# A change to a kernel

A Trainium2 kernel in raw Bass. Each change is traced through the code before it is run; then its result is given, and at the end why.

## The inputs

From the reference program:

~~~python
D_MODEL = 1024
BATCH = 1
SEQ = 512
DEPTH = 1
DEC_BATCH = 1
DEC_SEQ = 512
PAST_LEN = 128
MEM_LEN = 256
MLA_HEADS = 8
QK_NOPE_DIM = 64
QK_ROPE_DIM = 32
V_HEAD_DIM = 64
Q_LORA_RANK = 384
KV_LORA_RANK = 256
MLA_WIDTH = MLA_HEADS * V_HEAD_DIM
FNET_GROUPS = 4
FNET_GROUP_DIM = 128
FNET_WIDTH = FNET_GROUPS * FNET_GROUP_DIM
MIX_WIDTH = MLA_WIDTH + FNET_WIDTH
IN_WIDTH = Q_LORA_RANK + KV_LORA_RANK + QK_ROPE_DIM + FNET_WIDTH
XATTN_HEADS = 4
XATTN_HEAD_DIM = D_MODEL // XATTN_HEADS
D_FF = -(-8 * D_MODEL // (3 * 256)) * 256
ROPE_BASE = 10000.0
Q_BLOCK = 128
NORM_EPS = 1e-6
kernel_name = "hymba_mla_fnet_memory_encoder"
_drawn_inputs = setup_inputs
def setup_inputs(seed: int = 0) -> dict:
    key = jax.random.key(seed)
    ks = jax.random.split(key, 24)
    f32 = jnp.float32
    def w(k, shape, fan_in):
        return jax.random.normal(k, shape, f32) * (fan_in ** -0.5)
    def gain(k, shape):
        return 1.0 + 0.01 * jax.random.normal(k, shape, f32)
    L = DEPTH
    return {
        "x_prompt": jax.random.normal(ks[0], (BATCH, SEQ, D_MODEL), f32),
        "x_sample": jax.random.normal(ks[1], (DEC_BATCH, DEC_SEQ, D_MODEL), f32),
        "mem_prompt": jax.random.normal(ks[2], (BATCH, MEM_LEN, D_MODEL), f32),
        "mem_sample": jax.random.normal(ks[3], (DEC_BATCH, MEM_LEN, D_MODEL), f32),
        "ln_mix_g": gain(ks[4], (L, D_MODEL)),
        "w_in": w(ks[5], (L, D_MODEL, IN_WIDTH), D_MODEL),
        "q_norm_g": gain(ks[6], (L, Q_LORA_RANK)),
        "w_uq": w(ks[7], (L, Q_LORA_RANK, MLA_HEADS * (QK_NOPE_DIM + QK_ROPE_DIM)), Q_LORA_RANK),
        "kv_norm_g": gain(ks[8], (L, KV_LORA_RANK)),
        "w_ukv": w(ks[9], (L, KV_LORA_RANK, MLA_HEADS * (QK_NOPE_DIM + V_HEAD_DIM)), KV_LORA_RANK),
        "w_fnet": w(ks[10], (L, FNET_GROUPS, FNET_GROUP_DIM, FNET_GROUP_DIM), FNET_GROUP_DIM),
        "w_out": w(ks[11], (L, MIX_WIDTH, D_MODEL), MIX_WIDTH),
        "ln_x_g": gain(ks[12], (L, D_MODEL)),
        "mem_norm_g": gain(ks[13], (L, D_MODEL)),
        "w_xq": w(ks[14], (L, D_MODEL, D_MODEL), D_MODEL),
        "w_xkv": w(ks[15], (L, D_MODEL, 2 * D_MODEL), D_MODEL),
        "w_xo": w(ks[16], (L, D_MODEL, D_MODEL), D_MODEL),
        "ln_ffn_g": gain(ks[17], (L, D_MODEL)),
        "w_gate_up": w(ks[18], (L, D_MODEL, 2 * D_FF), D_MODEL),
        "w_down": w(ks[19], (L, D_FF, D_MODEL), D_FF),
        "final_norm_g": gain(ks[20], (D_MODEL,)),
    }
def setup_inputs(seed=0):
    import zlib
    import numpy as np
    out = dict(_drawn_inputs(seed))
    spreads = {}
    factors = {'ln_mix_g': 8.0,
     'q_norm_g': 8.0,
     'kv_norm_g': 8.0,
     'ln_x_g': 8.0,
     'mem_norm_g': 8.0,
     'ln_ffn_g': 8.0,
     'final_norm_g': 5.908}
    for name, (base, spread) in spreads.items():
        noise = np.random.default_rng([zlib.crc32(name.encode()), seed]).standard_normal(out[name].shape)
        drawn = base * np.exp(spread * noise) if base else spread * noise
        out[name] = __import__('jax').numpy.asarray(drawn.astype(out[name].dtype))
    for name, factor in factors.items():
        out[name] = (out[name] * factor).astype(out[name].dtype)
    return out
~~~

## The kernel

This version passes the check below. Parts that the changes do not touch are left out, as marked.

~~~python
from contextlib import ExitStack
import numpy as np
import concourse.bass as bass
from concourse import mybir
F32 = mybir.dt.float32
F32R = mybir.dt.float32r
ALU = mybir.AluOpType
ACT = mybir.ActivationFunctionType
AX = mybir.AxisListType
ds = bass.ds
P = 128
BANK = 512
BANKS = 8
RING = 6
EPS = 1e-6
class Count:
    def __init__(self, sem, per, bias=0):
        self.sem, self.per, self.bias = sem, per, bias
    def at(self, g, n):
        return self.bias + g * self.per + n
def constant_tables(seq, rope_dim, rope_base, gdim):
# ... lines 22 to 31 left out
    norm = 1.0 / np.sqrt(seq * gdim)
    dft = np.stack([np.cos(theta) * norm, -np.sin(theta) * norm], axis=1).reshape(P, -1).astype(f)
    c = np.arange(gdim)
# ... lines 35 to 41 stand in the diff
    QR, KR = w_uq.shape[0], w_ukv.shape[0]
    FG, FD = w_fnet.shape[0], w_fnet.shape[1]
    FW = FG * FD
    ROPE = w_in.shape[1] - QR - KR - FW
    HALF = ROPE // 2
    HEADS = 8
    DQ = w_uq.shape[1] // HEADS
# ... lines 49 to 51 left out
    XH = 4
    XD = D // XH
    FF = w_down.shape[0]
    T = S // P
    MT = M // P
    KD = D // P
    ZW = QR + KR + ROPE
    ZP = ZW // 2
    CQ, CK = QR // P, KR // P
# ... lines 61 to 65 left out
    assert (T, FG, DV, ROOT, KD) == (4, 4, 64, T, 8) and DKV == P and FD == P and CHUNKS % 2 == 1
    OUT_ROWS = [(k + PAIRS) % KD for k in range(KD)]
# ... lines 68 to 74 stand in the diff
             ("q0", T, (w_uq, CQ, 0, QP)),
             ("kv0", T, (w_ukv, CK, 0, BANK)), ("kv1", T, (w_ukv, CK, BANK, BANK)),
             ("q1", T, (w_uq, CQ, QP, QP)),
# ... lines 78 to 84 left out
    for name, count, product in order:
        TEN[name] = tenancies
# ... lines 87 to 95 left out
    NW = len(tiles)
# ... lines 97 to 117 left out
    with ctx:
        nc_base = (nc.sbuf_base + 63) // 64 * 64
        K = 1024
        def at(name, kb, shape, dt=F32):
            return nc.alloc_sbuf_tensor_at(name, shape, dt, offset=nc_base + int(kb * K))
        def sem(name):
            return ctx.enter_context(nc.semaphore(name))
        x_res = at("x_res", 0, [P, G * T, D])
        w_hi = at("w_hi", 32, [P, RING, BANK], F32R)
        w_lo = at("w_lo", 44, [P, RING, BANK], F32R)
        w_raw = at("w_raw", 56, [P, RING, BANK])
        ident = at("ident", 68, [P, P])
        rope = at("rope", 68.5, [P, 2, T, HALF])
        stats = at("stats", 69, [P, 128])
        dft_hi = at("dft_hi", 70, [P, 2, 4, P], F32R)
        dft_lo = at("dft_lo", 74, [P, 2, 4, P], F32R)
        cw_hi = at("cw_hi", 78, [P, FG, 2, P], F32R)
        cw_lo = at("cw_lo", 82, [P, FG, 2, P], F32R)
        act_hi = at("act_hi", 86, [P, KD, S], F32R)
        act_lo = at("act_lo", 102, [P, KD, S], F32R)
        R = 118
        dft_raw = at("dft_raw", R + 77, [P, 2, 4, P])
        chan_raw = at("chan_raw", R + 81, [P, 2, P])
        fnet_raw = at("fnet_raw", R + 82, [P, FG, P])
# ... lines 142 to 147 stand in the diff
        v_hi = at("v_hi", R + 16, [P, FG, S], F32R)
        v_lo = at("v_lo", R + 24, [P, FG, S], F32R)
        f_hi = at("f_hi", R + 32, [P, FG, 4, 2, P], F32R)
# ... lines 151 to 187 left out
        xpt_hi = at("xpt_hi", R + 72, [P, 2, MT, S], F32R)
        xpt_lo = at("xpt_lo", R + 80, [P, 2, MT, S], F32R)
# ... lines 190 to 208 left out
        y_gain = at("y_gain", 174, [P, D])
        ps = ctx.enter_context(nc.psum_tensor("ps", [P, BANKS, BANK], F32))
        mean_sq = stats[:, 0:8]
# ... lines 212 to 217 stand in the diff
        rowinv = stats[:, 56:64]
        half_sq = stats[:, 64:68]
        raw_full = [Count(sem(f"raw_full{s}"), NW // RING * 16) for s in range(RING)]
        w_hi_done = Count(sem("w_hi_done"), NW)
        w_ready = Count(sem("w_ready"), NW, RING)
        w_used = Count(sem("w_used"), NW - len(pass_end))
        psum_full = Count(sem("psum_full"), tenancies, 8)
        psum_free = Count(sem("psum_free"), tenancies, 1)
        const_in = sem("const_in")
        chan_in = sem("chan_in")
        const_mid = sem("const_mid")
        cw_full = sem("cw_full")
        cw_hi_done = sem("cw_hi_done")
        const_ready = sem("const_ready")
        dft_ready = sem("dft_ready")
        x_in = [sem(f"x_in{t}") for t in range(T)]
        x1_in = sem("x1_in")
        ident_in = sem("ident_in")
        gain_n_in = sem("gain_n_in")
        cgain_in = sem("cgain_in")
        mem_in = sem("mem_in")
        xgain_in = sem("xgain_in")
        ffn_gain_in = sem("ffn_gain_in")
# ... lines 241 to 247 stand in the diff
        v_ready = Count(sem("v_ready"), FG)
        u_even = Count(sem("u_even"), FG)
        o1_copied = Count(sem("o1_copied"), FG)
        fodd_hi = Count(sem("fodd_hi"), FG)
        f_ready = Count(sem("f_ready"), FG)
# ... lines 253 to 322 left out
        x22_gained = sem("x22_gained")
        half_eps = sem("half_eps")
# ... lines 325 to 340 stand in the diff
            n += count
        hi_done.per = n
        scale = float(DQ) ** -0.5
        xscale = float(XD) ** -0.5
        def wait_tile_used(eng, g, w):
            if w in pass_end:
                eng.wait_ge(psum_full.sem, psum_full.at(g, pass_end[w]))
            else:
                eng.wait_ge(w_used.sem, w_used.at(g, w + 1 - sum(e < w for e in pass_end)))
        NORM3 = 0
# ... lines 351 to 392 left out
        XS_BANK = [(TEN["xo0"] + i) % BANKS for i in range(4)]
        XT_BANK = [(TEN["xo0"] + i) % BANKS for i in (4, 5)]
        XO_BANK = [(TEN["xo0"] + i) % BANKS for i in (6, 7)]
        QK_BANK = (0, 7)
        S_BANK = (5, 6, 1, 2)
        TV_BANK = 3
        assert S_BANK[1] == S_BANK[0] + 1 and S_BANK[3] == S_BANK[2] + 1
# ... lines 400 to 428 stand in the diff
                    sp.dma_start(m_tok[:, t, :], mem[g, t * P:(t + 1) * P, :]).then_inc(mem_in, 16)
                sp.dma_start(m_gain[:], mem_norm_g.partition_broadcast(P)).then_inc(mem_in, 16)
                sp.dma_start(x_gain[:], ln_x_g.partition_broadcast(P)).then_inc(xgain_in, 16)
# ... lines 432 to 438 stand in the diff
            def first_tile(v):
                q, p = VISITS[v]
# ... lines 441 to 530 left out
        def _(pool):
            pool.sem_inc(w_ready.sem, w_ready.bias)
            pool.sem_inc(y_ready.sem, y_ready.bias)
            def sub(out, whole, hi):
                return nc.gpsimd.tensor_tensor(out, whole, hi.bitcast(F32), ALU.subtract)
            def weight_lo(g, w):
# ... lines 537 to 539 left out
                sub(w_lo[:, s, 0:n], w_raw[:, s, 0:n], w_hi[:, s, 0:n]).then_inc(w_ready.sem, 1)
            def weights_lo(g, name, start=0, stop=None):
                nk = next(p[1] for m, _, p in order if m == name)
# ... lines 543 to 550 stand in the diff
                pool.wait_ge(fodd_hi.sem, fodd_hi.at(g, c + 1))
                sub(f_lo[:, c, 2:4].rearrange("p k r c -> p (k r) c"), f_odd[:, c % 2],
                    f_hi[:, c, 2:4].rearrange("p k r c -> p (k r) c")).then_inc(f_ready.sem, 1)
            def rotate_key(g):
                pool.wait_ge(psum_free.sem, psum_free.at(g, TEN["z1"] + T))
# ... lines 556 to 575 left out
            def head_out(g, h, pair, j, staging):
# ... lines 577 to 582 left out
                sub(act_lo[o, pair, :], y_sum[o, :], act_hi[o, pair, :]).then_inc(y_ready.sem, 1)
                pool.wait_ge(y_ready.sem, y_ready.at(g, h + 1))
            for g in range(G):
# ... lines 586 to 591 stand in the diff
                    weights_lo(g, f"z{i}", 6, 8)
# ... lines 593 to 595 left out
                pool.wait_ge(psum_free.sem, psum_free.at(g, TEN["kv0"] + T))
# ... lines 597 to 677 left out
        def _(act):
            def copy(out, in_):
                return nc.scalar.activation(out, in_, ACT.Copy)
# ... lines 681 to 683 left out
            def weight_hi(g, w):
                n = tiles[w % NW].shape[1]
                s = w % RING
                act.wait_ge(raw_full[s].sem, raw_full[s].at(g, (w // RING + 1) * 16))
                copy(w_hi[:, s, 0:n], w_raw[:, s, 0:n]).then_inc(w_hi_done.sem, 1)
            def weights_hi(g, name, start=0, stop=None):
                nk = next(p[1] for m, _, p in order if m == name)
                for w in range(W[name] + start, W[name] + (nk if stop is None else stop)):
                    wait_tile_used(act, g, w)
                    weight_hi(g, w + RING)
            def square(g, n, src, junk, col, width):
                if n is not None:
                    act.wait_ge(squares.sem, squares.at(g, n))
                return nc.scalar.activation(junk, src, ACT.Square, scale=float(width) ** -0.5,
                                            accum_out=mean_sq[:, col:col + 1]).then_inc(squares.sem, 1)
            def root(g, n, start, cols):
                act.wait_ge(squares.sem, squares.at(g, n))
                nc.scalar.activation(std[:, start:start + cols], mean_sq[:, start:start + cols], ACT.Sqrt,
                                     bias=eps[:, 0:1]).then_inc(stds.sem, 1)
            def hi_out(g, ten, out, in_):
                act.wait_ge(psum_full.sem, psum_full.at(g, ten + 1))
                copy(out, in_).then_inc(hi_done.sem, 1)
            def bank(ten, n=BANK):
                return ps[:, ten % BANKS, 0:n]
# ... lines 708 to 743 left out
            def head_slot(g, h, slot, pair, first=False, scores=True, qk=True):
# ... lines 745 to 756 left out
                if scores:
# ... lines 758 to 780 stand in the diff
                    weights_hi(g, "z0", c, c + 1)
                def fourier_in(c):
                    ten = FA[c]
                    hi_out(g, ten, f_hi[:, c, 0:2].rearrange("p k r c -> p (k r c)"), bank(ten))
                    act.wait_ge(psum_free.sem, psum_free.at(g, ten + 2))
# ... lines 786 to 852 left out
                def x_exp(h):
                    act.wait_ge(xnegated.sem, xnegated.at(g, h + 1))
                    for t in range(T):
                        c = (h % 2) * T + t
                        nc.scalar.activation(xprob[:, h % 2, t, :],
                                             ps[:, XS_BANK[h % 2 * 2 + t // 2], (t % 2) * M:(t % 2 + 1) * M], ACT.Exp,
                                             bias=negmax[:, c:c + 1], scale=xscale,
# ... lines 860 to 867 stand in the diff
                        copy(act_hi[:, 2 * h + d, :], ps[:, XO_BANK[d], :]).then_inc(xo_hi.sem, 1)
                weights_hi(g, "xq1", 0, 4)
# ... lines 870 to 882 left out
                for t in range(T):
                    weights_hi(g, "xo0", t, t + 1)
# ... lines 885 to 891 stand in the diff
                copy(h_hi[p][:, k, :], ps[:, NORM3 + f, :]).then_inc(hi_done.sem, 1)
            for f in range(4):
                first_hi(f)
            act.wait_ge(psum_free.sem, psum_free.at(G, 0))
# ... lines 896 to 1036 left out
        def _(dve):
# ... lines 1038 to 1041 left out
            def sub(out, whole, hi):
                return nc.vector.tensor_tensor(out, whole, hi.bitcast(F32), ALU.subtract)
            def bank(ten, n=BANK):
                return ps[:, ten % BANKS, 0:n]
            def tile4(ten):
                return bank(ten).rearrange("p (a b) -> p a b", b=P)
            def lo_out(g, n, ten, out, in_, hi):
                dve.wait_ge(hi_done.sem, hi_done.at(g, n + 1))
                sub(out, in_, hi).then_inc(psum_free.sem, 1)
            def invert(g, batch, cols, start=0):
                dve.wait_ge(stds.sem, stds.at(g, batch + 1))
                nc.vector.reciprocal(rstd[:, start:start + cols], std[:, start:start + cols]).then_inc(rstds.sem, 1)
                dve.wait_ge(rstds.sem, rstds.at(g, batch + 1))
            def normed(out, src, col, gain):
                return nc.vector.scalar_tensor_tensor(out=out, in0=src, scalar=rstd[:, col:col + 1], in1=gain,
                                                      op0=ALU.mult, op1=ALU.mult)
            def transposed_lo(g, name, t, dst_hi, dst_lo):
                for j in range(2):
# ... lines 1060 to 1073 stand in the diff
                    sub(lo[0:DQ, slot, :], ps[0:DQ, QK_BANK[j], :], hi[0:DQ, slot, :]).then_inc(qk_free.sem, 1)
            def head_max(g, h, slot, half):
# ... lines 1076 to 1136 left out
            def add_to_x(g, name, half):
                for t in range(T):
# ... lines 1139 to 1141 left out
                    nc.vector.tensor_tensor(o, bank(ten), o, ALU.add).then_inc(psum_free.sem, 1)
            for g in range(G):
                def norm_x(g, t, dst, gain, ten_used):
# ... lines 1145 to 1160 stand in the diff
                    ten = FA[c]
                    o = (slice(None), c, slice(0, 2))
                    dve.wait_ge(hi_done.sem, hi_done.at(g, HI["chan01"] + c + 1))
                    sub(f_lo[o].rearrange("p k r c -> p (k r c)"), bank(ten),
                        f_hi[o].rearrange("p k r c -> p (k r c)")).then_inc(psum_free.sem, 1)
# ... lines 1166 to 1181 left out
                for i in range(2):
                    fourier_in(2 * i)
                    fourier_in(2 * i + 1)
# ... lines 1185 to 1191 stand in the diff
                invert(g, 0, 2 * T)
                for t in range(T):
                    a, b = z[:, t, 0:QR], z[:, t, QR:QR + KR]
                    normed(a, a, t, c_gain[:, 0:QR]).then_inc(c_normed.sem, 1)
                    normed(b, b, T + t, c_gain[:, QR:QR + KR]).then_inc(c_normed.sem, 1)
# ... lines 1197 to 1232 left out
                        lo_out(g, HI["mem"] + 2 * t + j, ten, mt_lo[o], tile4(ten), mt_hi[o])
# ... lines 1234 to 1264 left out
                def x_normalise(h):
# ... lines 1266 to 1269 left out
                    for t in range(T):
                        c = (h % 2) * T + t
                        nc.vector.tensor_scalar(xprob[:, h % 2, t, :], xprob[:, h % 2, t, :], rowinv[:, c:c + 1],
# ... lines 1273 to 1280 stand in the diff
                        sub(act_lo[:, 2 * h + d, :], ps[:, XO_BANK[d], :], act_hi[:, 2 * h + d, :]).then_inc(xo_free.sem, 1)
                x_scores(0)
# ... lines 1283 to 1287 left out
                for h in range(XH):
                    if h + 2 < XH:
                        x_scores(h + 2)
                    if h + 1 < XH:
                        x_prob_t(h + 1)
# ... lines 1293 to 1304 stand in the diff
                    dve.wait_ge(w_ready.sem, w_ready.at(G, 4))
                else:
                    dve.wait_ge(w_ready.sem, w_ready.at(G, max(AT[q - 1, p] for p in SUM_OF) + 1))
# ... lines 1308 to 1501 left out
        def _(pe):
# ... lines 1503 to 1509 left out
            def bank(ten, n=BANK):
                return ps[:, ten % BANKS, 0:n]
            def claim(g, ten):
                pe.wait_ge(psum_free.sem, psum_free.at(g, max(ten - BANKS + 1, 0)))
            def by_tokens(g, name, s_hi, s_lo, count, rows=None, before=None, steps=None):
                nk, n = next((p[1], p[3]) for m, _, p in order if m == name)
                for k in steps or range(nk):
                    w = W[name] + k
                    s = w % RING
                    if before and k in before:
                        before[k]()
                    pe.wait_ge(w_ready.sem, w_ready.at(g, w + 1))
                    for t in range(count):
                        if k == 0:
                            claim(g, TEN[name] + t)
                        o = slice(t * P, (t + 1) * P)
                        r = rows[k] if rows else k
                        last = three(bank(TEN[name] + t, n), s_hi[:, r, o], s_lo[:, r, o], w_hi[:, s, 0:n],
                                     w_lo[:, s, 0:n], k == 0, k == nk - 1)
                        if k == nk - 1:
# ... lines 1530 to 1546 stand in the diff
                                     m_lo[:, k, 0:n], k == 0, k == KD - 1)
                        if k == KD - 1:
                            last.then_inc(psum_full.sem, 1)
                    if k < KD - 1:
                        last.then_inc(w_used.sem, 1)
            def transpose_tokens(g, ten0, h_count, src):
                pe.wait_ge(h_ready.sem, h_ready.at(g, h_count))
                for j in range(2):
                    claim(g, ten0 + j)
                    for i in range(4):
# ... lines 1557 to 1577 stand in the diff
                    pe.wait_ge(qk_free.sem, qk_free.at(g, 2 * h + j - 1))
                    for t in range(T):
                        last = nc.tensor.transpose(ps[0:DQ, QK_BANK[j], t * P:(t + 1) * P], src[:, t, :], ident[:])
                    last.then_inc(qk_full.sem, 1)
# ... lines 1582 to 1598 left out
            def head_values(g, h, slot):
                pe.wait_ge(vs_ready.sem, vs_ready.at(g, h + 1))
                for b in range(T):
                    pe.wait_ge(t_free.sem, t_free.at(g, 5 * h + max(b + 1, 3)))
                    out = ps[:, TV_BANK + (5 * slot + 4) % 2, :]
                    nc.tensor.matmul(out, v_st[:, slot, b, :], pt_hi[:, b, :], start=(b == 0), stop=False)
# ... lines 1605 to 1613 stand in the diff
                        claim(g, ten)
                        for i in range(2):
                            o = slice((2 * b + i) * P, (2 * b + i + 1) * P)
                            last = three(ps[:, ten % BANKS, i * 2 * P:(i + 1) * 2 * P], v_hi[:, c, o], v_lo[:, c, o],
                                         cw_hi[:, c].rearrange("p a d -> p (a d)"),
                                         cw_lo[:, c].rearrange("p a d -> p (a d)"), True, True)
                        last.then_inc(psum_full.sem, 1)
                def fourier_positions(c):
# ... lines 1622 to 1625 left out
                    pe.wait_ge(psum_free.sem, psum_free.at(g, FA[c] + 1))
                    for k in range(ROOT):
                        for a in range(2):
                            last = three(ps[:, ten % BANKS, K1[k] * P:(K1[k] + 1) * P], f_hi[:, c, k, a, :],
# ... lines 1630 to 1636 stand in the diff
                for c in range(FG):
                    fourier_positions(c)
                pe.wait_ge(c_normed.sem, c_normed.at(g, 2 * T))
                for f in range(CQ + CK):
                    claim(g, TEN["c"] + f)
                    for t in range(T):
                        last = nc.tensor.transpose(ps[:, (TEN["c"] + f) % BANKS, t * P:(t + 1) * P],
# ... lines 1644 to 1696 left out
                pe.wait_ge(psum_free.sem, psum_free.at(g, TEN["mem"] + 2 * MT))
# ... lines 1698 to 1706 left out
                def x_scores(h):
                    if h >= 2:
                        pe.wait_ge(xexps.sem, xexps.at(g, T * (h - 1)))
                    for p in range(2):
                        for t in range(2 * p, 2 * p + 2):
                            for d in range(2):
                                k = 2 * h + d
                                o = slice(t * P, (t + 1) * P)
                                last = three(ps[:, XS_BANK[h % 2 * 2 + p], (t % 2) * M:(t % 2 + 1) * M], qx_hi[:, k, o],
                                             qx_lo[:, k, o], kx_hi[:, k, :], kx_lo[:, k, :], d == 0, d == 1)
                        last.then_inc(xs_full.sem, 1)
                def x_prob_t(h):
                    pe.wait_ge(xprob_ready.sem, xprob_ready.at(g, T * h + T))
                    for b in range(MT):
# ... lines 1721 to 1733 stand in the diff
                        o = slice(h * XD + d * P, h * XD + (d + 1) * P)
                        for b in range(MT):
                            last = three(ps[:, XO_BANK[d], :], vx_hi[:, b, o], vx_lo[:, b, o], xpt_hi[:, h % 2, b, :],
                                         xpt_lo[:, h % 2, b, :], b == 0, b == MT - 1)
                        last.then_inc(xo_full.sem, 1)
# ... lines 1739 to 1750 left out
                pe.wait_ge(xexps.sem, xexps.at(g, T * XH))
                pe.wait_ge(xo_free.sem, xo_free.at(g, 2 * (XH - 1)))
                def heads_out():
# ... lines 1754 to 1760 stand in the diff
                             "P7": BANK_V, "P4": BANK_V}[p], :]
                pe.wait_ge(w_ready.sem, w_ready.at(G, v + 1))
                if p == "P1":
                    if q < AHEAD:
                        pe.wait_ge(psum_free.sem, psum_free.at(G, NORM3 + bank_x(q) + 1))
# ... lines 1766 to 1785 left out
                for k in range(4):
# ... lines 1787 to 1792 left out
                    last = three(out, w_hi[:, s, o], w_lo[:, s, o], h_hi[p][:, k, :], h_lo[p][:, k, :],
                                 k == 0 and p not in ("P2", "P4"), k == 3, p in ("P2", "P4"))
                last.then_inc(visit_done, 1)
            def second_group(f, bank):
                for t in range(T):
                    last = nc.tensor.transpose(ps[:, bank, t * P:(t + 1) * P],
                                               h3_tok[:, t, f * P:(f + 1) * P], ident[:])
# ... lines 1800 to 1806 stand in the diff
            product(5)
# ... lines 1808 to 1866 left out
                down_tile(len(DOWN) - 1, c, t)
# ... lines 1868 to 1880 stand in the diff
    arrays["final_norm_g"] = np.ascontiguousarray(np.asarray(inputs["final_norm_g"]))
# ... lines 1882 to 1889 left out
~~~

## The check

Each version is built for the chip and then run in the instruction-level simulator with its race detector on. The run must end, and the outputs must be finite and agree with the reference within bounds. A version can fail by a data race, a semaphore race, a deadlock, NaN or inf, wrong values, a read of memory that it has not written, or a refusal by the build. The simulator fills memory that was never written with NaN and refuses most reads of bytes that still belong to an earlier tile.

## Change 1, to the kernel above

~~~diff
--- before.py
+++ after.py
@@ -35,7 +35,7 @@
     phi = 2 * np.pi * ((c[:, None] * c[None, :]) % gdim) / gdim
     chan = np.concatenate([np.cos(phi), np.sin(phi)], axis=1).astype(f)
     return np.ascontiguousarray(np.concatenate([np.eye(P, dtype=f), cos, sin, dft, chan], axis=1))
-def build(nc, x, mem, tables, ln_pair, w_in, q_norm_g, w_uq, kv_norm_g, w_ukv, w_fnet, w_out, ln_x_g,
+def build(nc, x, x_t, mem, tables, ln_pair, ln_cols, w_in, q_norm_g, w_uq, kv_norm_g, w_ukv, w_fnet, w_out, ln_x_g,
           mem_norm_g, w_xq, w_xkv, w_xo, w_gate_up, w_down, final_norm_g, y):
     G, S, D = x.shape
     M = mem.shape[1]
@@ -68,7 +68,7 @@
     tiles, pass_end = [], {}
     W = {}
     TEN = {}
-    order = [("norm1", 2 * T, None), ("u", 4, (w_in, KD, ZW, BANK)),
+    order = [("u", 4, (w_in, KD, ZW, BANK)),
              ("chan01", 4, None), ("z0", T, (w_in, KD, 0, ZP)),
              ("chan23", 4, None), ("z1", T, (w_in, KD, ZP, ZP)),
              ("positions", FG, None), ("c", CQ + CK, None),
@@ -142,6 +142,8 @@
         junk1 = at("junk1", R + 0, [P, T, D])
         gain_n = at("gain_n", R + 32, [P, D])
         h_tok = at("h_tok", R + 40, [P, T, D])
+        xt_raw = at("xt_raw", R + 40, [P, KD, S])
+        rstd_row = at("rstd_row", R + 56, [P, S])
         c_junk = at("c_junk", R + 70, [P, QR])
         u_t = at("u_t", R + 0, [P, FG, S])
         v_f = at("v_f", R + 8, [P, FG, S])
@@ -212,6 +214,7 @@
         std = stats[:, 8:16]
         rstd = stats[:, 16:24]
         eps = stats[:, 24:25]
+        mix_gain = stats[:, 96:96 + KD]
         rowmax = stats[:, 32:40]
         negmax = stats[:, 40:48]
         rowsum = stats[:, 48:56]
@@ -241,7 +244,13 @@
         squares = Count(sem("squares"), 4 * T + MT, T)
         stds = Count(sem("stds"), 4, 1)
         rstds = Count(sem("rstds"), 4, 1)
-        h_ready = Count(sem("h_ready"), 2 * T + MT, T)
+        h_ready = Count(sem("h_ready"), T + MT)
+        cols_in = sem("cols_in")
+        xt_in = [sem(f"xt_in{r}") for r in range(4)]
+        xt_hi = Count(sem("xt_hi"), KD)
+        xt_lo = Count(sem("xt_lo"), KD)
+        row_full = sem("row_full")
+        row_copied = sem("row_copied")
         hi_done = Count(sem("hi_done"), 0)
         v_ready_f = Count(sem("v_ready_f"), FG)
         v_hi_done = Count(sem("v_hi_done"), FG)
@@ -325,16 +334,16 @@
         y22_ready = sem("y22_ready")
         out_ready = sem("out_ready")
         xs_full = Count(sem("xs_full"), 2 * XH)
-        xt_full = Count(sem("xt_full"), MT * XH)
-        xt_hi = Count(sem("xt_hi"), MT * XH)
-        xt_free = Count(sem("xt_free"), MT * XH)
+        xp_full = Count(sem("xp_full"), MT * XH)
+        xp_hi = Count(sem("xp_hi"), MT * XH)
+        xp_free = Count(sem("xp_free"), MT * XH)
         xo_full = Count(sem("xo_full"), 2 * XH)
         xo_hi = Count(sem("xo_hi"), 2 * XH)
         xo_free = Count(sem("xo_free"), 2 * XH)
         out_sent = sem("out_sent")
         HI = {}
         n = 0
-        for name, count in (("norm1", 2 * T), ("chan01", 2), ("chan23", 2), ("positions", FG), ("c", CQ + CK),
+        for name, count in (("chan01", 2), ("chan23", 2), ("positions", FG), ("c", CQ + CK),
                             ("mem", 2 * MT), ("xk0", 4), ("n2t0", 2), ("xk1", 4), ("n2t1", 2), ("xv0", MT),
                             ("n2t2", 2), ("n2t3", 2), ("xv1", MT), ("xq0", 4), ("xq1", 4)):
             HI[name] = n
@@ -400,29 +409,47 @@
         assert TEN["out0"] % BANKS == TEN["kv1"] % BANKS == TEN["xq0"] % BANKS == TEN["xo0"] % BANKS == 5
         LOOPED = (HEADS - 4) // 2
         CW_BANK = BANKS - 2
+        ROW_BANK = CW_BANK - 1
         K1 = [0, 2, 1, 3]
         block = ctx.enter_context(nc.Block())
         @block.sync
         def _(sp):
-            sp.dma_start(ident[:], tables[:, 0:P]).then_inc(ident_in, 16)
-            for t in range(T):
-                sp.dma_start(x_res[:, t, :], x[0, t * P:(t + 1) * P, :]).then_inc(x_in[t], 16)
-            sp.dma_start(gain_n[:], ln_pair[0].partition_broadcast(P)).then_inc(gain_n_in, 16)
+            def load_tile(g, w):
+                sp.wait_ge(w_ready.sem, w_ready.at(g, w - RING + 1))
+                src = tiles[w]
+                sp.dma_start(w_raw[:, w % RING, 0:src.shape[1]], src).then_inc(raw_full[w % RING].sem, 16)
+            def load_xt(g, k):
+                sp.dma_start(xt_raw[:, k, :], x_t[g, k * P:(k + 1) * P, :]).then_inc(xt_in[k % 4], 16)
+            def load_first_tile(w):
+                src = tiles[w]
+                sp.dma_start(w_raw[:, w % RING, 0:src.shape[1]], src).then_inc(raw_full[w % RING].sem, 16)
+            sp.dma_start(stats[:, 96:96 + KD], ln_cols[:, :]).then_inc(cols_in, 16)
+            for k in range(KD):
+                if k >= 4:
+                    sp.wait_ge(xt_in[k % 4], 16)
+                load_xt(0, k)
+                if k < RING:
+                    load_first_tile(k)
+                else:
+                    load_tile(0, k)
+                if 1 <= k <= T:
+                    t = k - 1
+                    sp.dma_start(x_res[:, t, :], x[0, t * P:(t + 1) * P, :]).then_inc(x_in[t], 16)
+                if k == 5:
+                    sp.dma_start(ident[:], tables[:, 0:P]).then_inc(ident_in, 16)
             c0 = P + 2 * T * HALF
             sp.dma_start(chan_raw[:].rearrange("p a c -> p (a c)"),
                          tables[:, c0 + 8 * P:c0 + 10 * P]).then_inc(chan_in, 16)
             sp.dma_start(fnet_raw[:], w_fnet.rearrange("g c d -> c g d")).then_inc(chan_in, 16)
+            for w in range(KD, KD + 4):
+                load_tile(0, w)
             sp.dma_start(dft_raw[:].rearrange("p a k n -> p (a k n)"), tables[:, c0:c0 + 8 * P]).then_inc(const_in, 16)
             sp.dma_start(rope[:].rearrange("p a t h -> p (a t h)"), tables[:, P:c0]).then_inc(const_in, 16)
-            def load_tile(g, w):
-                sp.wait_ge(w_ready.sem, w_ready.at(g, w - RING + 1))
-                src = tiles[w]
-                sp.dma_start(w_raw[:, w % RING, 0:src.shape[1]], src).then_inc(raw_full[w % RING].sem, 16)
             for g in range(G):
                 sp.wait_ge(psum_full.sem, psum_full.at(g, -2 * T + 1))
                 sp.dma_start(c_gain[:, 0:QR], q_norm_g.partition_broadcast(P)).then_inc(cgain_in, 16)
                 sp.dma_start(c_gain[:, QR:QR + KR], kv_norm_g.partition_broadcast(P)).then_inc(cgain_in, 16)
-                for w in range(W["out0"] + 2 * RING):
+                for w in range(KD + 4 if g == 0 else 0, W["out0"] + 2 * RING):
                     load_tile(g, w)
                 sp.wait_ge(y_ready.sem, y_ready.at(g, HEADS))
                 for t in range(MT):
@@ -432,7 +459,13 @@
                 for w in range(W["out0"] + 2 * RING, NW):
                     if w == W["xo0"] + RING:
                         sp.wait_ge(xs_full.sem, xs_full.at(g, 2 * XH))
-                        sp.dma_start(gain_n[:], ln_pair[g].partition_broadcast(P)).then_inc(gain_n_in, 16)
+                        if g == 0:
+                            for k in range(KD):
+                                if k >= 4:
+                                    sp.wait_ge(xt_in[k % 4], 16 * 3)
+                                load_xt(1, k)
+                        else:
+                            sp.dma_start(gain_n[:], ln_pair[1].partition_broadcast(P)).then_inc(gain_n_in, 16)
                     load_tile(g, w)
             sp.wait_ge(psum_full.sem, psum_full.at(G, -2 * T + 1))
             sp.dma_start(gain3[:], ln_pair[1].partition_broadcast(P)).then_inc(ffn_gain_in, 16)
@@ -543,8 +576,6 @@
                 for w in range(W[name] + start, W[name] + (nk if stop is None else stop)):
                     weight_lo(g, w + RING)
             pool.wait_ge(eps_set, 1)
-            pool.wait_ge(const_mid, 1)
-            sub(dft_lo[:], dft_raw[:], dft_hi[:]).then_inc(dft_ready, 1)
             for w in range(RING):
                 weight_lo(0, w)
             def odd_lo(g, c):
@@ -586,6 +617,9 @@
                 weights_lo(g, "u")
                 for i in range(2):
                     weights_lo(g, f"z{i}", 0, 4)
+                    if g == 0 and i == 0:
+                        pool.wait_ge(const_mid, 1)
+                        sub(dft_lo[:], dft_raw[:], dft_hi[:]).then_inc(dft_ready, 1)
                     odd_lo(g, 2 * i)
                     weights_lo(g, f"z{i}", 4, 6)
                     odd_lo(g, 2 * i + 1)
@@ -758,23 +792,41 @@
                     head_exp(g, h + 1, 1 - slot, (2, 3))
                     head_normalise(g, h + 1, 1 - slot)
                     head_value(g, h + 1, 1 - slot)
-            for t in range(T):
-                act.wait_ge(x_in[t], 16)
-                square(0, None, x_res[:, t, :], junk1[:, t, :], t, D)
-            root(0, 0, 0, T)
-            act.wait_ge(const_in, 2 * 16)
-            copy(dft_hi[:], dft_raw[:]).then_inc(const_mid, 1)
-            for w in range(RING):
-                weight_hi(0, w)
-            act.wait_ge(cw_full, 2)
-            for a in range(2):
-                copy(cw_hi[:, :, a, :], ps[:, CW_BANK + a, :].rearrange("p (g d) -> p g d", g=FG)).then_inc(cw_hi_done, 1)
+            def column_hi(g, k):
+                act.wait_ge(xt_in[k % 4], 16 * (2 * g + k // 4 + 1))
+                if g > 0:
+                    wait_tile_used(act, g - 1, W["xo1"] + k)
+                nc.scalar.activation(act_hi[:, k, :], xt_raw[:, k, :], ACT.Copy,
+                                     scale=mix_gain[:, k:k + 1]).then_inc(xt_hi.sem, 1)
+            act.wait_ge(cols_in, 16)
+            for k in range(RING):
+                column_hi(0, k)
+                weight_hi(0, k)
+                if 1 <= k <= T:
+                    t = k - 1
+                    act.wait_ge(x_in[t], 16)
+                    square(0, None, x_res[:, t, :], junk1[:, t, :], t, D)
+                if k == T:
+                    root(0, 0, 0, T)
+            for k in range(RING, KD):
+                column_hi(0, k)
+                weights_hi(0, "u", k - RING, k - RING + 1)
             for t in range(T):
                 act.dma_start(x_res[:, T + t, :], x[1, t * P:(t + 1) * P, :]).then_inc(x1_in, 16)
             for g in range(G):
-                for f in range(KD):
-                    hi_out(g, TEN["norm1"] + f, act_hi[:, f, :], bank(TEN["norm1"] + f))
-                weights_hi(g, "u")
+                if g == 0:
+                    weights_hi(g, "u", KD - RING, KD)
+                act.wait_ge(row_full, g + 1)
+                copy(rstd_row[:], ps[:, ROW_BANK, :]).then_inc(row_copied, 1)
+                if g == 0:
+                    act.wait_ge(cw_full, 2)
+                    for a in range(2):
+                        copy(cw_hi[:, :, a, :], ps[:, CW_BANK + a, :].rearrange("p (g d) -> p g d", g=FG)
+                             ).then_inc(cw_hi_done, 1)
+                    act.wait_ge(const_in, 2 * 16)
+                    copy(dft_hi[:], dft_raw[:]).then_inc(const_mid, 1)
+                else:
+                    weights_hi(g, "u")
                 for c in range(FG):
                     act.wait_ge(v_ready_f.sem, v_ready_f.at(g, c + 1))
                     copy(v_hi[:, c, :], v_f[:, c, :]).then_inc(v_hi_done.sem, 1)
@@ -860,8 +912,8 @@
                                              accum_out=rowsum[:, c:c + 1]).then_inc(xexps.sem, 1)
                 def x_prob_t(h):
                     for b in range(MT):
-                        act.wait_ge(xt_full.sem, xt_full.at(g, MT * h + b + 1))
-                        copy(xpt_hi[:, h % 2, b, :], ps[:, XT_BANK[b], :]).then_inc(xt_hi.sem, 1)
+                        act.wait_ge(xp_full.sem, xp_full.at(g, MT * h + b + 1))
+                        copy(xpt_hi[:, h % 2, b, :], ps[:, XT_BANK[b], :]).then_inc(xp_hi.sem, 1)
                 def x_out(h):
                     for d in range(2):
                         act.wait_ge(xo_full.sem, xo_full.at(g, 2 * h + d + 1))
@@ -885,7 +937,10 @@
                     square(g, None, x_res[:, g * -T + (T + t), :], junk1[:, t, :], t, D)
                 root(g, 4 * T + MT, 0, T)
                 weights_hi(g, "xo0", T, KD)
-                weights_hi(g, "xo1")
+                for k in range(KD):
+                    weights_hi(g, "xo1", k, k + 1)
+                    if g == 0:
+                        column_hi(1, k)
             def first_hi(f):
                 p, k = ("P1", "P2")[f // 4], f % 4
                 act.wait_ge(psum_full.sem, psum_full.at(G, NORM3 + f + 1))
@@ -1060,14 +1115,15 @@
                     ten = TEN[name] + j
                     o = (slice(None), slice(4 * j, 4 * j + 4), slice(t * P, (t + 1) * P))
                     lo_out(g, HI[name] + j, ten, dst_lo[o], tile4(ten), dst_hi[o])
-            dve.wait_ge(gain_n_in, 16)
-            invert(0, -1, T)
-            for t in range(T):
-                normed(h_tok[:, t, :], x_res[:, t, :], t, gain_n[:]).then_inc(h_ready.sem, 1)
-            for a in range(2):
-                dve.wait_ge(cw_hi_done, a + 1)
-                sub(cw_lo[:, :, a, :], ps[:, CW_BANK + a, :].rearrange("p (g d) -> p g d", g=FG),
-                    cw_hi[:, :, a, :]).then_inc(const_ready, 1)
+            def column_lo(g, k):
+                dve.wait_ge(xt_hi.sem, xt_hi.at(g, k + 1))
+                nc.vector.scalar_tensor_tensor(out=act_lo[:, k, :], in0=xt_raw[:, k, :], scalar=mix_gain[:, k:k + 1],
+                                               in1=act_hi[:, k, :].bitcast(F32), op0=ALU.mult,
+                                               op1=ALU.subtract).then_inc(xt_lo.sem, 1)
+            for k in range(KD):
+                column_lo(0, k)
+                if k == T:
+                    invert(0, -1, T)
             def head_qk(g, h, slot):
                 for j, (hi, lo) in enumerate(((qt_hi, qt_lo), (kt_hi, kt_lo))):
                     dve.wait_ge(qk_hi.sem, qk_hi.at(g, 2 * h + j + 1))
@@ -1145,16 +1201,19 @@
                     if ten_used is not None:
                         dve.wait_ge(psum_full.sem, psum_full.at(g, ten_used))
                     normed(dst, x_res[:, g * T + t, :], t, gain).then_inc(h_ready.sem, 1)
-                for f in range(KD):
-                    ten = TEN["norm1"] + f
-                    lo_out(g, HI["norm1"] + f, ten, act_lo[:, f, :], bank(ten), act_hi[:, f, :])
+                dve.wait_ge(row_copied, g + 1)
                 for c in range(FG):
                     ten = TEN["u"] + c
                     dve.wait_ge(psum_full.sem, psum_full.at(g, ten + 1))
-                    nc.vector.tensor_copy(u_t[:, c, :], bank(ten)).then_inc(psum_free.sem, 1)
+                    nc.vector.tensor_tensor(u_t[:, c, :], bank(ten), rstd_row[:], ALU.mult).then_inc(psum_free.sem, 1)
                 dve.wait_ge(psum_free.sem, psum_free.at(g, TEN["u"] + FG))
                 for c in range(FG):
                     butterflies(g, c)
+                if g == 0:
+                    for a in range(2):
+                        dve.wait_ge(cw_hi_done, a + 1)
+                        sub(cw_lo[:, :, a, :], ps[:, CW_BANK + a, :].rearrange("p (g d) -> p g d", g=FG),
+                            cw_hi[:, :, a, :]).then_inc(const_ready, 1)
                 for c in range(FG):
                     butterflies_lo(g, c)
                 def fourier_in(c):
@@ -1185,7 +1244,10 @@
                     for t in range(T):
                         ten = TEN[f"z{i}"] + t
                         dve.wait_ge(psum_full.sem, psum_full.at(g, ten + 1))
-                        nc.vector.tensor_copy(z[:, t, i * ZP:(i + 1) * ZP], bank(ten, ZP)).then_inc(psum_free.sem, 1)
+                        if g == 0 and i == 0 and t == 0:
+                            dve.wait_ge(dft_ready, 1)
+                        nc.vector.tensor_scalar(z[:, t, i * ZP:(i + 1) * ZP], bank(ten, ZP), rstd[:, t:t + 1], None,
+                                                ALU.mult).then_inc(psum_free.sem, 1)
                 fourier_out(0)
                 fourier_out(1)
                 dve.wait_ge(cgain_in, (g + 1) * 32)
@@ -1273,8 +1335,8 @@
                                                 None, ALU.mult).then_inc(xprob_ready.sem, 1)
                 def x_prob_t(h):
                     for b in range(MT):
-                        dve.wait_ge(xt_hi.sem, xt_hi.at(g, MT * h + b + 1))
-                        sub(xpt_lo[:, h % 2, b, :], ps[:, XT_BANK[b], :], xpt_hi[:, h % 2, b, :]).then_inc(xt_free.sem, 1)
+                        dve.wait_ge(xp_hi.sem, xp_hi.at(g, MT * h + b + 1))
+                        sub(xpt_lo[:, h % 2, b, :], ps[:, XT_BANK[b], :], xpt_hi[:, h % 2, b, :]).then_inc(xp_free.sem, 1)
                 def x_out(h):
                     for d in range(2):
                         dve.wait_ge(xo_hi.sem, xo_hi.at(g, 2 * h + d + 1))
@@ -1293,12 +1355,18 @@
                     if h + 2 < XH:
                         x_normalise(h + 2)
                     x_out(h)
-                dve.wait_ge(gain_n_in, (g + 2) * 16)
                 invert(g, 3, T)
-                for t in range(T):
-                    normed(h_tok[:, t, :], x_res[:, g * -T + (T + t), :], t, gain_n[:]).then_inc(h_ready.sem, 1)
+                if g == 1:
+                    dve.wait_ge(gain_n_in, 16)
+                    for t in range(T):
+                        normed(h_tok[:, t, :], x_res[:, t, :], t, gain_n[:]).then_inc(h_ready.sem, 1)
                 add_to_x(g, "xo0", 0)
+                if g == 0:
+                    for k in range(KD - 1):
+                        column_lo(1, k)
                 add_to_x(g, "xo1", 1)
+                if g == 0:
+                    column_lo(1, KD - 1)
             def weight_sums(q):
                 dve.wait_ge(gu_in[q % 2], 16 * (q // 2 + 1))
                 if q == 0:
@@ -1530,17 +1598,19 @@
                             last.then_inc(psum_full.sem, 1)
                     if k < nk - 1:
                         last.then_inc(w_used.sem, 1)
-            def by_features(g, name, m_hi, m_lo, n, split=None, before=None):
+            def by_features(g, name, m_hi, m_lo, n, first=False, before=None):
                 for k in range(KD):
                     w = W[name] + k
                     s = w % RING
                     pe.wait_ge(w_ready.sem, w_ready.at(g, w + 1))
                     if before and k in before:
                         before[k]()
-                    if split is not None:
-                        pe.wait_ge(psum_free.sem, psum_free.at(g, split + k + 1))
+                    if first:
+                        pe.wait_ge(xt_lo.sem, xt_lo.at(g, k + 1))
                     for f in range(4):
-                        if k == 0:
+                        if k == 0 and first and g > 0:
+                            pe.wait_ge(psum_free.sem, psum_free.at(g, f - 4))
+                        if k == 0 and not first:
                             claim(g, TEN[name] + f)
                         o = slice(f * P, (f + 1) * P)
                         last = three(bank(TEN[name] + f, n), w_hi[:, s, o], w_lo[:, s, o], m_hi[:, k, 0:n],
@@ -1557,21 +1627,14 @@
                         o = slice((4 * j + i) * P, (4 * j + i + 1) * P)
                         last = nc.tensor.transpose(ps[:, (ten0 + j) % BANKS, i * P:(i + 1) * P], src[:, o], ident[:])
                     last.then_inc(psum_full.sem, 1)
-            def transpose_features(g, ten0, h_count, src, before=None):
+            def transpose_features(g, ten0, h_count, src):
                 pe.wait_ge(h_ready.sem, h_ready.at(g, h_count))
                 for f in range(KD):
-                    if before and f in before:
-                        before[f]()
                     claim(g, ten0 + f)
                     for t in range(T):
                         last = nc.tensor.transpose(ps[:, (ten0 + f) % BANKS, t * P:(t + 1) * P],
                                                    src[:, t, f * P:(f + 1) * P], ident[:])
                     last.then_inc(psum_full.sem, 1)
-            pe.wait_ge(ident_in, 16)
-            pe.wait_ge(chan_in, 2 * 16)
-            for a in range(2):
-                nc.tensor.matmul(ps[:, CW_BANK + a, :], chan_raw[:, a, :], fnet_raw[:].rearrange("p g d -> p (g d)"),
-                                 start=True, stop=True).then_inc(cw_full, 1)
             def head_transposes(g, h):
                 pe.wait_ge(staged.sem, staged.at(g, 2 * h + 2))
                 for j, src in enumerate((q_st, k_st)):
@@ -1605,9 +1668,23 @@
                     last = nc.tensor.matmul(out, v_st[:, slot, b, :], pt_lo[:, b, :], start=False, stop=(b == T - 1))
                 last.then_inc(t_full.sem, 1)
             for g in range(G):
-                transpose_features(g, TEN["norm1"], 0, h_tok, before={CW_BANK: lambda: pe.wait_ge(const_ready, 2)})
-                by_features(g, "u", act_hi, act_lo, S, split=TEN["norm1"])
+                def row_of_rstd():
+                    pe.wait_ge(ident_in, 16)
+                    pe.wait_ge(rstds.sem, rstds.at(g, 0))
+                    claim(g, ROW_BANK)
+                    for t in range(T):
+                        last = nc.tensor.matmul(ps[:, ROW_BANK, t * P:(t + 1) * P],
+                                                rstd[:, t:t + 1].broadcast_to([P, P]), ident[:], start=True, stop=True)
+                    last.then_inc(row_full, 1)
+                by_features(g, "u", act_hi, act_lo, S, first=True, before={KD - 1: row_of_rstd})
+                def channel_weights():
+                    pe.wait_ge(chan_in, 2 * 16)
+                    for a in range(2):
+                        nc.tensor.matmul(ps[:, CW_BANK + a, :], chan_raw[:, a, :],
+                                         fnet_raw[:].rearrange("p g d -> p (g d)"),
+                                         start=True, stop=True).then_inc(cw_full, 1)
                 def fourier_channels(c):
+                    pe.wait_ge(const_ready, 2)
                     pe.wait_ge(v_ready.sem, v_ready.at(g, c + 1))
                     for b in range(2):
                         ten = FA[c] + b
@@ -1630,7 +1707,8 @@
                                          f_lo[:, c, k, a, :], dft_hi[:, a, k, :], dft_lo[:, a, k, :],
                                          a == 0, a == 1)
                     last.then_inc(psum_full.sem, 1)
-                by_tokens(g, "z0", act_hi, act_lo, T, before={4: lambda: fourier_channels(0),
+                by_tokens(g, "z0", act_hi, act_lo, T, before={**({1: channel_weights} if g == 0 else {}),
+                                                              4: lambda: fourier_channels(0),
                                                               6: lambda: fourier_channels(1)})
                 by_tokens(g, "z1", act_hi, act_lo, T, before={3: lambda: fourier_channels(2),
                                                               5: lambda: fourier_channels(3)})
@@ -1721,13 +1799,13 @@
                         if h == 0:
                             pe.wait_ge(psum_free.sem, psum_free.at(g, TEN["xq1"] + b + 1))
                         if h >= 1:
-                            pe.wait_ge(xt_free.sem, xt_free.at(g, MT * (h - 1) + b + 1))
+                            pe.wait_ge(xp_free.sem, xp_free.at(g, MT * (h - 1) + b + 1))
                         for t in range(T):
                             last = nc.tensor.transpose(ps[:, XT_BANK[b], t * P:(t + 1) * P],
                                                        xprob[:, h % 2, t, b * P:(b + 1) * P], ident[:])
-                        last.then_inc(xt_full.sem, 1)
+                        last.then_inc(xp_full.sem, 1)
                 def x_out(h):
-                    pe.wait_ge(xt_free.sem, xt_free.at(g, MT * h + MT))
+                    pe.wait_ge(xp_free.sem, xp_free.at(g, MT * h + MT))
                     for d in range(2):
                         if h >= 1:
                             pe.wait_ge(xo_free.sem, xo_free.at(g, 2 * (h - 1) + d + 1))
@@ -1754,7 +1832,7 @@
                     pe.wait_ge(xo_free.sem, xo_free.at(g, 2 * XH))
                 by_tokens(g, "xo0", act_hi, act_lo, T, before={KD - 2: heads_out})
                 by_tokens(g, "xo1", act_hi, act_lo, T)
-            transpose_features(G, NORM3, 0, h_tok)
+            transpose_features(G, NORM3, T, h_tok)
             def product(v):
                 q, p = VISITS[v]
                 out = ps[:, {"P1": bank_x(q), "P2": bank_x(q), "P6": BANK_Y, "P5": BANK_Z, "P3": BANK_W,
@@ -1800,7 +1878,7 @@
                 last.then_inc(b1_full, 1)
             for v in range(5):
                 product(v)
-            pe.wait_ge(h_ready.sem, h_ready.at(G, T))
+            pe.wait_ge(h_ready.sem, h_ready.at(G, 2 * T))
             for k in range(4):
                 pe.wait_ge(psum_free.sem, psum_free.at(G, NORM3 + B12_BANK[k] + 1))
                 second_group(k, B12_BANK[k])
@@ -1868,13 +1946,16 @@
 def kernel(**inputs):
     import concourse.bacc as bacc
     from concourse.bass_utils import run_bass_kernel_spmd
+    x = np.stack([np.asarray(inputs["x_prompt"])[0], np.asarray(inputs["x_sample"])[0]])
     arrays = {
-        "x": np.stack([np.asarray(inputs["x_prompt"])[0], np.asarray(inputs["x_sample"])[0]]),
+        "x": x,
+        "x_t": np.ascontiguousarray(x.transpose(0, 2, 1)),
         "mem": np.stack([np.asarray(inputs["mem_prompt"])[0], np.asarray(inputs["mem_sample"])[0]]),
     }
     G, S, D = arrays["x"].shape
     arrays["tables"] = constant_tables(S, 32, 10000.0, 128)
     arrays["ln_pair"] = np.stack([np.asarray(inputs["ln_mix_g"])[0], np.asarray(inputs["ln_ffn_g"])[0]])
+    arrays["ln_cols"] = np.ascontiguousarray(np.asarray(inputs["ln_mix_g"])[0].reshape(-1, P).T)
     for name in ("w_in", "q_norm_g", "w_uq", "kv_norm_g", "w_ukv", "w_fnet", "w_out", "ln_x_g",
                  "mem_norm_g", "w_xq", "w_xkv", "w_xo", "w_gate_up", "w_down"):
         arrays[name] = np.ascontiguousarray(np.asarray(inputs[name])[0])
~~~

### Trace

**Step 1, hunks in order.**
- `build` gains `x_t`, `ln_cols`.
- `order` and `HI` lose `norm1`: eight tenancies and eight `hi_done` counts.
- `xt_raw` takes R+40..56 (over `h_tok`), `rstd_row` R+56..58, `mix_gain` stats 96:104.
- `h_ready` becomes per 6, bias 0. New semaphores are `cols_in`, `xt_in[4]`, `xt_hi/lo`, `row_full`, `row_copied`; the probability set is renamed `xp_*`.
- SP: new prologue, reload of `xt_raw` for group 1, `gain_n` once.
- Pool: `dft_lo` moves into z0.
- ACT: `column_hi`, the row copy, later `cw_hi` and `dft_hi`.
- DVE: `column_lo`, rstd multiplies on u and z0/z1, later `cw_lo`.
- PE: `first` path, `row_of_rstd` (bank 5), `channel_weights` (banks 6, 7) in z0, new `h_ready` waits.
- Host: two arrays.

**Step 2, is the algebra kept?** The norm was x·rstd·gain. Features now carry x·gain, and rstd is per token. u is [feature, token], so it needs a row. `rstd[:, t:t+1].broadcast_to([P, P])` against `ident` gives out[m,n] = sum_k rstd[k]·I[k,n] = rstd[n]. z has tokens on partitions and uses `rstd[:, t:t+1]`. `column_lo` forms xt·gain − hi, the right residue. `ln_cols` is reshape(8,128).T, so column k holds features 128k onward, as in `x_t`. The array order matches the signature.

**Step 3, operands.** `column_hi` is an ACT Copy with a [P,1] scale; ScalarE accepts pointer scales. `scalar_tensor_tensor` has two SBUF tensors, both starting at partition 0. The u multiply has one PSUM input and one SBUF input. The row matmul writes 128 columns four times in one bank with start=True; nothing accumulates, and clearing bits leaves the data. A step-0 stationary operand keeps its partition in dim 0.

**Step 4, do banks shift?** Eight tenancies disappear, so every `TEN % 8` is kept: u 0..3, chan01 4..7, z0 8..11, z1 16..19, c 24..28, kv1 at 37 (bank 5), out0 at 45. xo0 begins at bank 5, xo1 holds banks 1..4. Group 1's u waits `psum_free.at(g, f - 4)`. f=0, bank 0, was xo0's fourth tenancy, index N−5, and N−4 frees cover it. f=1 is xo1's first, index N−4, covered by N−3. f=3 is N−2, covered by N−1. Exact. At g=0 nothing used those banks.

**Step 5, bank 5.** `claim(g, ROW_BANK)` waits for all frees of the preceding group. ACT reads after `row_full`. `fourier_channels(0)` with b=1 also writes bank 5, and its claim is only `psum_free.at(g,0)`. Could it overtake the ACT read? It waits `v_ready`, which comes from butterflies on DVE after `dve.wait_ge(row_copied, g + 1)`. Ordered.

**Step 6, banks 6 and 7.** PE writes them before z0 k=1. ACT copies after `cw_full` 2, DVE subtracts each after `cw_hi_done` a+1, so the two readers are never on one bank. Channel outputs wait `const_ready` 2, which stays 2 in group 1.

**Step 7, prologue progress at g=0.** SP k=0..3 runs freely; k=4 waits `xt_in[0]`≥16. k=6 waits for tile 0's low part: ACT `weight_hi(0,0)` follows `column_hi(0,0)`, which needs only landed DMAs. ACT k=6 waits for tile 0 used; PE needs `xt_lo` 1, from DVE after `xt_hi` 1. DVE k=4 then runs `invert(0,-1)`: `stds` 1 comes from root after four squares. PE k=7 waits `rstds.at(0,0)`=1 and `ident_in`, sent at SP k=5. No cycle.

ACT then handles tiles 8..13. Tile 13 needs all of u full and its own load; SP waits for tile 7's low part, which Pool reaches. The row copy releases DVE, u banks are freed, PE enters z0, k=1 produces `cw_full`, ACT continues. Before k=4 PE waits for `v_ready(1)` and `const_ready`: DVE provides them after ACT's two `cw_hi` copies. Pool's `const_mid` wait follows tiles 14..17, which ACT converts in its c loop after tiles 8..11 are used, all before PE k=4. The internals of `butterflies` are left out.

**Step 8, DMA counts.** Each `xt_in` gets two DMAs per group: 16, 32, then 48, 64. `column_hi` waits 16·(2g+k//4+1): k=0,g=1 is 48; k=7,g=1 is 64. SP waits 16 or 48 before the second, so two in-flight transfers never share a count.

**Step 9, `rstds` and `h_ready`.** `rstds.at(1,0)` is 1+4 = 5: one initial plus four, the last from `invert(0,3)`, over squares of `x_res[T+t]`, group 1. rstd 0..3 survives until `invert(g,0,2*T)`, after the z multiplies. `h_ready` earns 6 per group, then 4 in g==1: 12+4 = 16 = `at(G,T)`, then 20 = `at(G,2T)`. Right.

**Step 10, overwriting `act_hi`.** `column_hi(1,k)` waits for tile xo1+k used. Its increment sits on the last matmul of k, and matmuls complete in order, so both `act_hi[:,k]` and `act_lo[:,k]` are read out. `column_lo` follows `xt_hi`. k=7 waits for xo1 full; PE needs no DVE add for that. Columns 0..6 precede `add_to_x(xo1)`, column 7 follows; PE at k=7 first claims bank 5 (all frees done), then waits `xt_lo` 8. No loop.

**Step 11, shared SBUF at the start.** `u_t` R+0..8 and `v_f` overlay `junk1`; squares precede `row_full`, hence DVE. `f_hi` R+32..48 overlays `xt_raw`; u cannot finish before `xt_lo` 8. `z` may overlay `dft_raw`; the new `dft_ready` wait on DVE covers it, and PE reads `chan_raw`, `fnet_raw` before z0 is full. The placement of `z`, `f_odd` and `c_gain` is left out. `rope` is behind `const_mid` for Pool and `dft_ready` for DVE.

**Step 12, group 1's `xt_raw` load.** SP writes R+40..56 once `xs_full` counts 8. Earlier `h_tok` was written there only after all `x_out`. If `vx` or `xprob` lay there, this would race; if only `qx` or `kx`, all scores are finished and it is safe. Those placements are left out. `gain_n` at R+32 was already loaded under this wait, which fits query data in that region. Nothing printed contradicts it.

**Step 13, weighing.** No count, bank or printed buffer disagrees. The riskiest new access is the `xt_raw` DMA of group 1, closed for score operands by `sp.wait_ge(xs_full.sem, xs_full.at(g, 2 * XH))`; its remaining doubt is the unseen layout. Next are old readers of `chan_raw` and `dft_raw`, now later. The forecast is a pass, with a data race as the alternative.

Verdict before the run: it passes the check (chance of passing: 75 in 100).

### Result

The version deadlocked.

~~~text
DeadlockException: Deadlock detected!
simulate(): machine quiescent with 18 timeline(s) still parked — deadlock:
  core 0 I-10420: parked on SemWait { wait: SyncWait { sync_type: semaphore, id: 107, ant_name: Some("w_ready"), wait_mode: sem_ge_imm, wait_value: Some(127), wait_reg: None }, receive_overhead_ns: 12 }
  core 0 I-1620: parked on SemWait { wait: SyncWait { sync_type: semaphore, id: 106, ant_name: Some("w_hi_done"), wait_mode: sem_ge_imm, wait_value: Some(121), wait_reg: None }, receive_overhead_ns: 35 }
  core 0 I-3441: parked on SemWait { wait: SyncWait { sync_type: semaphore, id: 140, ant_name: Some("row_full"), wait_mode: sem_ge_imm, wait_value: Some(2), wait_reg: None }, receive_overhead_ns: 8 }
[cut]
~~~

## Trying a fix

With `NW` = 114, the value that makes every printed wait agree, 121 is `w_hi_done.at(1, 7)`: Pool wants the high part of tile 6 of group 1. 127 is `w_ready.at(1, 7)`, PE's wait at k=6 of u and likewise SP's before tile 12; the cut message does not say whose. `row_full` at 2 is ACT's in group 1. Group 0's `weights_hi(g, "xo1", k, k + 1)` converts group 1's tiles 0 to 5 only. Tile 6 comes from `weights_hi(g, "u")`, which the change put in the `else` after `act.wait_ge(row_full, g + 1)`. PE raises `row_full` before k=7, beyond k=6: a cycle. Step 7 checked only group 0. ACT can convert u's following tiles before the row wait in both groups.

~~~diff
--- before.py
+++ after.py
@@ -815,6 +815,5 @@
                 act.dma_start(x_res[:, T + t, :], x[1, t * P:(t + 1) * P, :]).then_inc(x1_in, 16)
             for g in range(G):
-                if g == 0:
-                    weights_hi(g, "u", KD - RING, KD)
+                weights_hi(g, "u", KD - RING if g == 0 else 0, KD)
                 act.wait_ge(row_full, g + 1)
                 copy(rstd_row[:], ps[:, ROW_BANK, :]).then_inc(row_copied, 1)
@@ -826,6 +825,4 @@
                     act.wait_ge(const_in, 2 * 16)
                     copy(dft_hi[:], dft_raw[:]).then_inc(const_mid, 1)
-                else:
-                    weights_hi(g, "u")
                 for c in range(FG):
                     act.wait_ge(v_ready_f.sem, v_ready_f.at(g, c + 1))
~~~

ACT now supplies tiles 6 and 7 of group 1 once tiles 0 and 1 are used, so PE reaches `row_of_rstd` and finishes u without needing the row copy. ACT's last wait, for u's `psum_full`, follows from that, as in group 0. The number of conversions and their order are unchanged, so no count moves. What remains is a data race that the deadlock hid, most likely in the reload of `xt_raw` over buffers whose placement is left out. Chance of passing: 82 in 100.

The patched version passed the check.

The pass confirms the cycle as the fault: with u's conversions ahead of the row wait, group 1 ran to its end. The race that the forecast feared in the `xt_raw` reload did not show. The patch cures, but adds order in group 1: the row copy now follows u's `psum_full`. Converting tiles 6 and 7 alone before the wait would break the cycle too. Pool's wait on `w_hi_done` in `weight_lo` and the filling of `tiles`, whose length is `NW`, stand in left-out lines; that 121 is that wait is read from the message's value, and the printed waits of ACT and PE fit it. The patched version was not run on a chip.

## Why change 1 failed

A wait may stand ahead of ring refills only if its producer needs, before it signals, none of the tiles that are refilled after the wait. This comes from the code's own waits. Before the change, ACT's waits ahead of `weights_hi(g, "u")` were those of `hi_out` on `norm1`, fed by PE's transposes, which ran before `by_features` and needed no weight tile. The Trainium skill's page on debugging hangs names unsatisfiable semaphore waits as a cause, so a chip would hang too (not run).

The trace in hindsight. Step 7 is titled "prologue progress at g=0", and no step repeats that walk for g = 1, where ACT takes the `else` branch. Step 10 closes group 1 with "No loop" after looking only at PE's claim of bank 5 and `xt_lo` 8 at k = 7. It assumed that PE reaches k = 7.

Asking who converts tiles 6 and 7 of group 1, given `weight_hi(g, w + RING)` and RING = 6, would have shown the cycle. The last step named a data race as the alternative, although no step had walked ACT's order of waits past the first group. The counts in steps 4, 8 and 9 hold, and the patched version passed with them unchanged.

To carry over. When a wait is inserted ahead of work that refills a ring, and its producer sits late in the loop fed by that ring, walk each branch and each group separately. Count how many slots are already filled before the wait against how many the producer consumes before signalling.
